# A change to a kernel

A Trainium2 kernel in raw Bass. Each change is traced through the code before it is run; then its result is given, and at the end why.

## The inputs

From the reference program:

~~~python
D_MODEL = 2048
BATCH = 1
SEQ = 256
DEPTH = 2
D_CONV = 512
D_HGRN = 768
D_RET = 768
D_MIX = D_CONV + D_HGRN + D_RET
CONV_WIDTH = 31
HGRN_HEAD_DIM = 128
HGRN_HEADS = D_HGRN // HGRN_HEAD_DIM
RET_HEAD_DIM = 128
RET_HEADS = D_RET // RET_HEAD_DIM
CHUNK = 64
D_FF = 4 * D_MODEL
ROPE_BASE = 10000.0
LN_EPS = 1e-5
DEEPNORM_ALPHA = (2.0 * DEPTH) ** 0.25
DEEPNORM_BETA = (8.0 * DEPTH) ** -0.25
SPLITS = (D_CONV, D_CONV,
          D_HGRN, D_HGRN, D_HGRN, D_HGRN,
          D_RET, D_RET, D_RET, D_RET)
D_IN = sum(SPLITS)
HEAD_DIM = 128
GRID_W = 64
NA_HEADS = 6
NA_WIN_H = 8
NA_WIN_W = 16
DN_HEADS = 6
DN_CONV = 5
DN_CHUNK = 64
MEM_HEADS = 4
MEM_LEN = 256
DIFF_HEADS = 6
DIFF_VDIM = 2 * HEAD_DIM
Q_BLOCK = 128
ROPE_THETA = 10000.0
EPS = 1e-6
N_EVEN = (DEPTH + 1) // 2
N_ODD = DEPTH // 2
NA_W = NA_HEADS * HEAD_DIM
DN_W = DN_HEADS * HEAD_DIM
MEM_W = MEM_HEADS * HEAD_DIM
DIFF_W = DIFF_HEADS * DIFF_VDIM
MIX_W = NA_W + DN_W + MEM_W
def setup_inputs(seed=0):
    out = dict(first_inputs(seed))
    for name, value in second_inputs(seed + 1).items():
        if name != "x":
            out[name + "_2"] = value
    return out
def setup_inputs(seed=0):
    import zlib
    import numpy as np
    out = dict(_drawn_inputs(seed))
    spreads = {}
    factors = {'b_dw': 5.812,
     'conv_ln_g': 8.0,
     'conv_ln_b': 8.0,
     'hgrn_lb': 8.0,
     'hgrn_norm_g': 8.0,
     'ret_gn_g': 8.0,
     'ret_gn_b': 8.0,
     'mem_norm_g_2': 8.0,
     'na_q_norm_2': 8.0,
     'na_k_norm_2': 8.0,
     'na_rpb_2': 8.0,
     'dn_dt_bias_2': 8.0,
     'dn_out_norm_2': 3.271,
     'e_mem_q_norm_2': 8.0,
     'e_mem_k_norm_2': 8.0,
     'df_q_norm_2': 7.211,
     'df_k_norm_2': 8.0,
     'df_subln_2': 12.714,
     'o_mem_q_norm_2': 8.0,
     'o_mem_k_norm_2': 8.0}
    for name, (base, spread) in spreads.items():
        noise = np.random.default_rng([zlib.crc32(name.encode()), seed]).standard_normal(out[name].shape)
        drawn = base * np.exp(spread * noise) if base else spread * noise
        out[name] = __import__('jax').numpy.asarray(drawn.astype(out[name].dtype))
    for name, factor in factors.items():
        out[name] = (out[name] * factor).astype(out[name].dtype)
    return out
~~~

## The kernel

This version passes the check below. Parts that the changes do not touch are left out, as marked.

~~~python
import math
import numpy as np
import concourse.bass as bass
from concourse import mybir
F32 = mybir.dt.float32
F32R = mybir.dt.float32r
I32 = mybir.dt.int32
ACT = mybir.ActivationFunctionType
ALU = mybir.AluOpType
AX_X = mybir.AxisListType.X
P = 128
SEQ = 256
TT = SEQ // P
D = 2048
KT = D // P
NC = 512
# ... lines 17 to 19 left out
HD = 128
HALF = HD // 2
HW = HEADS * HD
CONV_C = 512
CONV_W = 31
D_IN = 2 * CONV_C + 8 * HW
# ... lines 26 to 28 left out
BLOCKS = 8
KB = KT // BLOCKS
AHEAD = 6
class Count:
    def __init__(self, sem, made=0):
        self.sem = sem
        self.made = self.first = made
        self.seen = {}
    def up(self, n=1):
        self.made += n
        return self.sem, n
    def now(self):
        return self.sem, self.made
    def next(self, who, n=1):
        self.seen[who] = self.seen.get(who, self.first) + n
        return self.sem, self.seen[who]
# ... lines 45 to 75 left out
        "c_rope": rope.reshape(SEQ, HD),
        "c_window": np.concatenate([window, window], 0)[:, ::-1].copy(),
        "c_pairs": np.ascontiguousarray((lev + lev.transpose(2, 1, 0)).reshape(P, 7 * P)),
    }
def set_up(nc, dram, out):
    k = Core()
    k.nc, k.dram, k.out = nc, dram, out
    k.at = {}
    def sb(name, address, shape, dtype=F32):
        size = 4 * int(np.prod(shape[1:]))
        return nc.alloc_sbuf_tensor_at("sb_" + name, shape, dtype, offset=base + address)
    def small(name, shape, dtype=F32):
        at = k.small
        k.small += (4 * int(np.prod(shape[1:])) + 31) // 32 * 32
        assert k.small <= k.small_end, name
        return sb(name, at, shape, dtype)
    k.sb, k.sb_small = sb, small
    K = 1024
    base = k.base = 33 * 512
    k.raw = sb("raw", 0, [P, BLOCKS, KB, NC])
    k.w_lo = sb("w_lo", 0, [P, BLOCKS, KB, NC], F32R)
    k.w_hi = sb("w_hi", 32 * K, [P, BLOCKS, KB, NC], F32R)
    k.x = sb("x", 64 * K, [P, TT, D])
    k.a_hi = sb("a_hi", 80 * K, [P, KT, SEQ], F32R)
    k.a_lo = sb("a_lo", 96 * K, [P, KT, SEQ], F32R)
    k.scratch = 80 * K
    k.p0 = 112 * K
    k.proj = sb("proj", k.p0, [P, TT, D_IN])
    k.f_hi = sb("f_hi", k.p0, [P, KT, SEQ], F32R)
    k.f_lo = sb("f_lo", k.p0 + 16 * K, [P, KT, SEQ], F32R)
    k.relu = sb("relu", k.p0 + 32 * K, [P, 2, TT, NC])
    k.relu2 = sb("relu2", k.p0 + 40 * K, [P, 2, TT, NC])
    t0 = 168 * K
    k.square = sb("square", t0, [P, 4, P])
    k.ident, k.tri, k.tri_t, k.ones = (k.square[:, n, :] for n in range(4))
    k.small, k.small_end = t0 + 2 * K, t0 + 4 * K
    k.stats = small("stats", [P, TT, D // NC, 6])
    k.mv = small("mv", [P, TT, 2])
    k.rstd = small("rstd", [P, TT])
    k.eps = small("eps", [P, 2])
    k.warm = small("warm", [P, 1])
    k.mixer_small = k.small
    k.cos = sb("cos", t0 + 4 * K, [P, TT, HALF])
    k.sin = sb("sin", t0 + 4 * K + 512, [P, TT, HALF])
    k.inv_freq = sb("inv_freq", t0 + 33 * K, [P, HALF])
    k.turns = sb("turns", t0 + 33 * K + 256, [P, TT, HALF])
    k.pos_i = sb("pos_i", t0 + 33 * K + 768, [P, TT], I32)
    k.pos_f = sb("pos_f", t0 + 33 * K + 800, [P, TT])
    k.gain = sb("gain", t0 + 5 * K, [P, D])
    k.shift = sb("shift", t0 + 13 * K, [P, D])
    k.t1 = t0 + 5 * K
    k.t2 = t0 + 21 * K
    k.ps_unit = nc.alloc_psum_tensor("ps_unit", [P, 2, TT, NC], F32)
    k.ps = nc.alloc_psum_tensor("ps_mix", [P, 4, NC], F32)
    def count(*names):
        return (Count(nc.alloc_semaphore(name)) for name in names)
    def later(made, *earlier):
        for old in earlier:
            k.taken_over.append((old, made))
        return (Count(old.sem, made) for old in earlier)
    k.count, k.later, k.taken_over = count, later, []
    k.raw_ready = [nc.alloc_semaphore(f"raw_ready{j}") for j in range(BLOCKS)]
    k.hi_ready = nc.alloc_semaphore("hi_ready")
    k.lo_ready = nc.alloc_semaphore("lo_ready")
    k.block_done = nc.alloc_semaphore("block_done")
    k.evacuated = nc.alloc_semaphore("evacuated")
    k.block0 = dict.fromkeys(("sp", "act", "dve", "pe", "pool"), 0)
    k.relu2_ready = nc.alloc_semaphore("relu2_ready")
    k.f_turned = nc.alloc_semaphore("f_turned")
    k.f_lo_ready = nc.alloc_semaphore("f_lo_ready")
# ... lines 146 to 152 stand in the diff
    return k
def sp_units(sp, k, weights, units, column=0):
    first = k.block0["sp"]
    k.block0["sp"] += units * BLOCKS
# ... lines 157 to 162 stand in the diff
        sp.wait_ge(k.block_done, b0 + (s * BLOCKS + j + 1))
        sp.dma_start(k.raw[:, j], w[:, KB * j:KB * (j + 1), bass.ds(column, NC)]).then_inc(k.raw_ready[j], 16)
def act_split(act, k, b0, c):
    j = c % BLOCKS
    act.wait_ge(k.raw_ready[j], b0 * 2 + 16 * (c // BLOCKS + 1))
    k.nc.scalar.activation(k.w_hi[:, j], k.raw[:, j], ACT.Copy).then_inc(k.hi_ready, 1)
def dve_split(dve, k, b0, c):
    j = c % BLOCKS
    dve.wait_ge(k.hi_ready, b0 + (c + 1))
    k.nc.vector.tensor_tensor(k.w_lo[:, j], k.raw[:, j], k.w_hi[:, j].bitcast(F32), ALU.subtract).then_inc(k.lo_ready, 1)
def pe_block(pe, k, b0, c, hi, lo):
    s, j = c // BLOCKS % 2, c % BLOCKS
    if j == 0:
        pe.wait_ge(k.evacuated, b0 + (c + BLOCKS))
    pe.wait_ge(k.lo_ready, b0 + (c + 1))
    for n in range(KB):
        kt = KB * j + n
        for t in range(TT):
            tokens = slice(t * P, (t + 1) * P)
            acc = k.ps_unit[:, s, t, :]
            w_hi, w_lo = k.w_hi[:, j, n, :], k.w_lo[:, j, n, :]
            k.nc.tensor.matmul(acc, hi[:, kt, tokens], w_hi, start=kt == 0, stop=False)
            k.nc.tensor.matmul(acc, hi[:, kt, tokens], w_lo, start=False, stop=False)
            last = k.nc.tensor.matmul(acc, lo[:, kt, tokens], w_hi, start=False, stop=kt == KT - 1)
    last.then_inc(k.block_done, 1)
def pe_units(pe, k, units, tile=None):
    first = k.block0["pe"]
    k.block0["pe"] += units * BLOCKS
    pairs = units // 2
    if tile:
        pe_turn_start(pe, k, tile)
        for c in range(2 * BLOCKS):
            if c < BLOCKS:
                pe_turn_step(pe, k, tile, c)
            pe_block(pe, k, first, c, k.a_hi, k.a_lo)
        first += 2 * BLOCKS
        pairs -= 1
    if pairs:
        with pe.Fori(0, pairs) as i:
            for c in range(2 * BLOCKS):
                pe_block(pe, k, i * (2 * BLOCKS) + first, c, k.a_hi, k.a_lo)
def split_units(eng, k, who, split, units, take=None, last=False):
    first = k.block0[who]
    k.block0[who] += units * BLOCKS
    pairs = units // 2
    def pair(b0, i, ending):
        for s in range(2):
            for c in range(AHEAD, AHEAD + BLOCKS):
                if take and c == AHEAD + BLOCKS - 1:
                    take(b0, s, i)
                if not (ending and s == 1 and c >= BLOCKS):
                    split(eng, k, b0, s * BLOCKS + c)
    loops = pairs - 1 if last else pairs
    if loops:
        with eng.Fori(0, loops) as i:
            pair(i * (2 * BLOCKS) + first, i, False)
    if last:
        pair(first + loops * 2 * BLOCKS, loops, True)
def no_blocks(n):
    pass
class Meanwhile:
    def __init__(self, eng, k, who, block, units, take=None):
        self.eng, self.k, self.block, self.take = eng, k, block, take
        self.ahead = 0 if who == "pe" else AHEAD
        self.first = k.block0[who]
        k.block0[who] += units * BLOCKS
        self.done, self.blocks = 0, units * BLOCKS
    def __call__(self, n):
        for _ in range(n):
            c = self.done
# ... lines 233 to 245 left out
def wait_unit(eng, k, b0, s):
    eng.wait_ge(k.block_done, b0 + (s + 2) * BLOCKS)
def act_take_proj(act, k, column=0):
    def take(b0, s, i):
        wait_unit(act, k, b0, s)
        k.nc.scalar.activation(k.proj[:, :, bass.ds(i * (2 * NC) + (column + s * NC), NC)], k.ps_unit[:, s],
# ... lines 252 to 257 left out
def residual(dve, k, b0, u, chunk):
    wait_unit(dve, k, b0, u)
    cols = bass.ds(chunk * NC, NC)
    k.nc.vector.tensor_tensor(k.x[:, :, cols], k.x[:, :, cols], k.ps_unit[:, u % 2],
                              ALU.add).then_inc(k.evacuated, BLOCKS)
    dve.wait_ge(k.evacuated, b0 + (u + 3) * BLOCKS)
    for t in range(TT):
        last = k.nc.vector.bn_stats(k.stats[:, t, bass.ds(chunk, 1), :].rearrange("p c s -> p (c s)"), k.x[:, t, cols])
    last.then_inc(k.stats_ready, 1)
def pe_turn_bank(pe, k, tile, g):
    pe.wait_ge(*k.turn_source.next("pe"))
    if g >= 4:
        pe.wait_ge(*k.turn_lo.next("pe bank"))
    bank = k.ps[:, g % 4, :].rearrange("p (a s) -> p a s", a=KB)
    for n in range(KB):
        for t in range(TT):
            last = k.nc.tensor.transpose(bank[:, n, t * P:(t + 1) * P], tile(KB * g + n, t), k.ident)
# ... lines 275 to 287 left out
def act_turn_bank(act, k, g):
    act.wait_ge(*k.turned.next("act"))
    k.nc.scalar.activation(k.a_hi[:, KB * g:KB * (g + 1), :],
                           k.ps[:, g % 4, :].rearrange("p (a s) -> p a s", a=KB), ACT.Copy).then_inc(*k.turn_hi.up())
def act_turn(act, k):
    for g in range(BLOCKS):
        act_turn_bank(act, k, g)
def dve_turn_bank(dve, k, g):
    dve.wait_ge(*k.turn_hi.next("dve"))
    part = slice(KB * g, KB * (g + 1))
    k.nc.vector.tensor_tensor(k.a_lo[:, part, :], k.ps[:, g % 4, :].rearrange("p (a s) -> p a s", a=KB),
                              k.a_hi[:, part, :].bitcast(F32), ALU.subtract).then_inc(*k.turn_lo.up())
def dve_turn_behind(dve, k):
    def after(chunk):
        banks = range(2 * chunk - 2, 2 * chunk) if chunk else ()
        for g in (*banks, *((6, 7) if chunk == D // NC - 1 else ())):
            dve_turn_bank(dve, k, g)
    return after
def dve_turn(dve, k):
    for g in range(BLOCKS):
        dve_turn_bank(dve, k, g)
def pool_rows(pool, k, *rows):
    for row, to in zip(rows, (k.gain, k.shift)):
        pool.dma_start(to[:], row.partition_broadcast(P)).then_inc(*k.row_in.up(16))
def no_step(chunk):
    pass
def dve_layer_norm(dve, k, units, done, run=no_blocks, after=no_step):
# ... lines 315 to 322 left out
    v.reciprocal(k.rstd[:], k.rstd[:]).then_inc(*k.dve_step.up())
    dve.wait_ge(*k.row_in.next("dve", 32))
    dve.wait_ge(*k.dve_step.now())
    for c in range(D // NC):
        cols = slice(c * NC, (c + 1) * NC)
        for t in range(TT):
            last = v.scalar_tensor_tensor(k.x[:, t, cols], k.x[:, t, cols], k.mv[:, t, 0:1], k.gain[:, cols],
# ... lines 330 to 333 left out
        for t in range(TT):
            last = v.scalar_tensor_tensor(k.x[:, t, cols], k.x[:, t, cols], k.rstd[:, t:t + 1], k.shift[:, cols],
# ... lines 336 to 341 left out
def act_layer_norm(act, k):
    act_sqrt_table(k)
    act.wait_ge(*k.aggregated.next("act"))
    k.nc.scalar.activation(k.rstd[:], k.mv[:, :, 1], ACT.Sqrt, bias=k.eps[:, 0:1]).then_inc(*k.root.up())
# ... lines 346 to 349 left out
FF_GROUPS = D_FF // D
FF_UNITS = 2 * (D // NC)
def sp_feed_forward(sp, k, w1, w2):
    first = k.block0["sp"]
    k.block0["sp"] += FF_GROUPS * FF_UNITS * BLOCKS
    w2_groups = w2.rearrange("(q kt p) n -> p q kt n", kt=KT, p=P)
    w1_rows = w1.rearrange("(kt p) n -> p kt n", p=P)
    with sp.Fori(0, FF_GROUPS) as q:
        b0 = q * (FF_UNITS * BLOCKS) + first
        for u in range(FF_UNITS):
            for j in range(BLOCKS):
                rows = slice(KB * j, KB * (j + 1))
                if u < 4:
                    src = w1_rows[:, rows, bass.ds(q * D + u * NC, NC)]
                else:
                    src = w2_groups[:, bass.ds(q, 1), rows, (u - 4) * NC:(u - 3) * NC].rearrange("p q kt n -> p (q kt) n")
                sp.wait_ge(k.block_done, b0 + (u * BLOCKS + j + 1))
                sp.dma_start(k.raw[:, j], src).then_inc(k.raw_ready[j], 16)
def pe_feed_forward(pe, k, layer, tile, between=None):
    first = k.block0["pe"]
    k.block0["pe"] += FF_GROUPS * FF_UNITS * BLOCKS
    done = layer * FF_GROUPS * 4
    def turn(n, u):
        pe.wait_ge(k.relu2_ready, n + (u + 3))
        pe.wait_ge(k.f_lo_ready, n + (u + 1))
        for kt in range(4):
            bank = k.ps[:, 2 * (u % 2) + kt // 2, :].rearrange("p (a s) -> p a s", a=2)
            for t in range(TT):
                last = k.nc.tensor.transpose(bank[:, kt % 2, t * P:(t + 1) * P],
                                             k.relu2[:, u % 2, t, kt * P:(kt + 1) * P], k.ident)
# ... lines 380 to 406 left out
def act_feed_forward(act, k, layer, between=None):
    first = k.block0["act"]
    k.block0["act"] += FF_GROUPS * FF_UNITS * BLOCKS
    done = layer * FF_GROUPS * 4
    def group(q, between=None):
        b0 = q * (FF_UNITS * BLOCKS) + first
        n = q * 4 + done
        for u in range(FF_UNITS):
            for j in range(AHEAD, AHEAD + 4):
                act_split(act, k, b0, u * BLOCKS + j)
                if between:
                    between(u, j - AHEAD)
# ... lines 419 to 422 left out
            for j in range(AHEAD + 4, AHEAD + 8):
                act_split(act, k, b0, u * BLOCKS + j)
                if between:
                    between(u, j - AHEAD)
# ... lines 427 to 434 left out
def pool_feed_forward(pool, k, layer):
    first = k.block0["pool"]
    k.block0["pool"] += FF_GROUPS * FF_UNITS * BLOCKS
# ... lines 438 to 446 left out
def dve_feed_forward(dve, k, layer, between=None):
    first = k.block0["dve"]
    k.block0["dve"] += FF_GROUPS * FF_UNITS * BLOCKS
    done = layer * FF_GROUPS * 4
    def group(q, between=None):
        b0 = q * (FF_UNITS * BLOCKS) + first
        n = q * 4 + done
        for u in range(FF_UNITS):
            for j in range(AHEAD, AHEAD + 4):
                dve_split(dve, k, b0, u * BLOCKS + j)
                if between:
                    between(u, j - AHEAD)
            if 1 <= u <= 4:
                dve.wait_ge(k.f_hi_ready, n + u)
                part = slice(4 * (u - 1), 4 * u)
                k.nc.vector.tensor_tensor(k.f_lo[:, part, :], turned_unit(k, u - 1), k.f_hi[:, part, :].bitcast(F32),
                                          ALU.subtract).then_inc(k.f_lo_ready, 1)
            for j in range(AHEAD + 4, AHEAD + 8):
                if u >= 4 and j == AHEAD + 7:
                    residual(dve, k, b0, u, u - 4)
                dve_split(dve, k, b0, u * BLOCKS + j)
                if between:
                    between(u, j - AHEAD)
# ... lines 470 to 482 left out
def first_mix_tile(k):
    def tile(kt, t):
        at = P * kt if kt < 4 else HQ + P * (kt - 4) if kt < 10 else RQ + P * (kt - 10)
        return k.proj[:, t, at:at + P]
    return tile
def first_buffers(k):
# ... lines 489 to 511 left out
    k.mem = k.sb("mem", t2, [P, TT, D])
    k.mem_gain = k.sb("mem_gain", k.p0 + 48 * K, [P, D])
    k.mem_stats = k.sb_small("mem_stats", [P, TT, D // NC, 6])
# ... lines 515 to 524 left out
    count = k.count
    k.conv_pad, k.conv_gate, k.h_gate, k.h_qsilu, k.r_gate = count("conv_pad", "conv_gate", "h_gate", "h_qsilu", "r_gate")
    k.conv_weights, k.conv_gated, k.conv_turned, k.conv_back, k.conv_var = \
        count("conv_weights", "conv_gated", "conv_turned", "conv_back", "conv_var")
    k.conv_root, k.conv_linear, k.conv_done, k.h_fT, k.h_f_read = \
        count("conv_root", "conv_linear", "conv_done", "h_fT", "h_f_read")
    k.h_kx, k.h_key, k.h_qT, k.h_query, k.h_cumulated = count("h_kx", "h_key", "h_qT", "h_query", "h_cumulated")
    k.h_o, k.h_square, k.h_msq, k.h_root, k.h_gated = count("h_o", "h_square", "h_msq", "h_root", "h_gated")
    k.r_roped, k.r_rope_free, k.r_qT, k.r_q, k.r_kT = count("r_roped", "r_rope_free", "r_qT", "r_q", "r_kT")
    k.r_k, k.r_o, k.r_var, k.r_root, k.r_key_roped = count("r_k", "r_o", "r_var", "r_root", "r_key_roped")
    k.conv_tap, k.h_rel, k.h_decay, k.h_factors, k.h_scores = count("conv_tap", "h_rel", "h_decay", "h_factors", "h_scores")
    k.h_score_kept, k.r_scores, k.r_kept, k.conv_rows_in, k.conv_norm_in = \
        count("h_score_kept", "r_scores", "r_kept", "conv_rows_in", "conv_norm_in")
    k.h_gain_in, k.h_mask_in, k.r_rows_in, k.h_lb_in, k.h_softplus = \
        count("h_gain_in", "h_mask_in", "r_rows_in", "h_lb_in", "h_softplus")
    k.h_softplus2, k.h_delta, k.h_lb_log, k.h_lbT = count("h_softplus2", "h_delta", "h_lb_log", "h_lbT")
# ... lines 541 to 693 left out
def pe_hgrn(pe, k, l, run):
# ... lines 695 to 718 left out
    for t in range(TT):
        for h in range(HEADS):
            o = scores[:, t * HEADS + h, :]
            v = slice(HI + h * HD, HI + (h + 1) * HD)
# ... lines 723 to 923 left out
def pool_retention(pool, k, l):
# ... lines 925 to 927 left out
    pool.wait_ge(k.evacuated, 2 * BLOCKS + k.block0["pool"] + RV // NC * BLOCKS)
    pool_rotate(pool, k, RQ)
    pool.sem_inc(*k.r_roped.up())
    pool_rotate(pool, k, RK)
    pool.sem_inc(*k.r_key_roped.up())
# ... lines 933 to 936 left out
def pe_retention(pe, k, l, run):
# ... lines 938 to 966 left out
    pe.wait_ge(*run.evacuated((RG - HQ + NC - 1) // NC))
    o = k.ps[:, 0:3, :].rearrange("p b (a e) -> p (b a) e", a=4)
    for t in range(TT):
        for h in range(HEADS):
            v = slice(RV + h * HD, RV + (h + 1) * HD)
# ... lines 972 to 997 left out
def dve_retention(dve, k, l, run):
# ... lines 999 to 1031 left out
    dve.sem_inc(*k.turn_source.up(BLOCKS - HEADS // 2))
# ... lines 1033 to 1038 left out
    for p in range(HEADS // 2):
        y, gate = pairs_at(k.proj, RQ)(p), pairs_at(k.proj, RG)(p)
        v.tensor_tensor(y, y, gate, ALU.mult).then_inc(*k.turn_source.up())
# ... lines 1042 to 1046 left out
MW = MEM_HEADS * HD
# ... lines 1048 to 1060 left out
OQ, OK, OV, OG = (n * DIFF_W for n in range(4))
def second_buffers(k):
# ... lines 1063 to 1067 left out
    k.normed_x = k.sb("normed_x", k.p0, [P, TT, D])
# ... lines 1069 to 1137 left out
    count, later = k.count, k.later
    k.mem_in, k.gw_in, k.even_rows_in, k.dn_pairs_in = \
        count("mem_in", "gw_in", "even_rows_in", "dn_pairs_in")
    k.o_rows_in, k.dn_tv, k.dn_vs_kept, k.dn_s_done, k.dn_s_kept = \
        count("o_rows_in", "dn_tv", "dn_vs_kept", "dn_s_done", "dn_s_kept")
    k.dn_ks, k.dn_ks_kept, k.dn_qs_done, k.dn_qs_kept, k.dn_tv2 = \
        count("dn_ks", "dn_ks_kept", "dn_qs_done", "dn_qs_kept", "dn_tv2")
    k.dn_v2_kept, k.dn_o, k.dn_o_kept, k.dn_osq, k.dn_oms = count("dn_v2_kept", "dn_o", "dn_o_kept", "dn_osq", "dn_oms")
    k.dn_oroot, = count("dn_oroot")
# ... lines 1147 to 1150 left out
    k.na_bias_in, = count("na_bias_in")
# ... lines 1152 to 1160 left out
    k.dn_beta_done, k.dn_g_done, k.dn_cums, k.dn_cum_kept, k.dn_tri_g = \
        count("dn_beta_done", "dn_g_done", "dn_cums", "dn_cum_kept", "dn_tri_g")
    k.dn_row, k.dn_rel, k.dn_decay, k.dn_gate_gained, k.dn_kk = \
        count("dn_row", "dn_rel", "dn_decay", "dn_gate_gained", "dn_kk")
    k.dn_qk_kept, k.dn_off_ready, k.dn_m_done, k.dn_m_kept, k.dn_up_done = \
        count("dn_qk_kept", "dn_off_ready", "dn_m_done", "dn_m_kept", "dn_up_done")
    k.dn_up_kept, k.dn_rows_kept, k.dn_pad, k.dn_it_done, k.dn_it_kept = \
        count("dn_up_kept", "dn_rows_kept", "dn_pad", "dn_it_done", "dn_it_kept")
    k.dn_e, = count("dn_e")
# ... lines 1170 to 1176 left out
    k.d_o, k.d_sq, k.d_y, k.o_root = count("d_o", "d_sq", "d_y", "o_root")
    k.o_scaled, k.heads_rooted = count("o_scaled", "heads_rooted")
    return free
def act_rms(act, k, src, junk):
# ... lines 1181 to 1184 left out
    k.nc.scalar.activation(k.ss[:, :, 1], k.ss[:, :, 0], ACT.Sqrt, scale=1.0 / D, bias=k.eps[:, 1:2])\
# ... lines 1186 to 1201 left out
def dve_rms(dve, k, src, dst, gain, run=no_blocks, after=no_step):
# ... lines 1203 to 1206 left out
    for c in range(D // NC):
        cols = slice(c * NC, (c + 1) * NC)
        for t in range(TT):
            last = v.scalar_tensor_tensor(dst[:, t, cols], src[:, t, cols], k.ss[:, t, 1:2], gain[:, cols],
                                          ALU.mult, ALU.mult)
        last.then_inc(*k.turn_source.up(2))
        run(1)
        after(c)
def dve_memory(dve, k):
# ... lines 1216 to 1219 left out
    def between(u, j):
        c, t = divmod(j, TT)
        cols = slice(c * NC, (c + 1) * NC)
        if u == 1:
            if j == 0:
                dve.wait_ge(*k.mem_in.next("dve", 32))
            ins = v.bn_stats(k.mem_stats[:, t, c, :], k.mem[:, t, cols])
# ... lines 1227 to 1237 left out
        elif u == 4:
            ins = v.scalar_tensor_tensor(k.mem[:, t, cols], k.mem[:, t, cols], k.mem_root[:, t:t + 1], k.mem_gain[:, cols],
                                         ALU.mult, ALU.mult)
            if t == TT - 1:
                ins.then_inc(*k.turn_source.up(2))
        elif u == 5:
            dve_turn_bank(dve, k, j)
    return between
def act_memory(act, k):
    def between(u, j):
# ... lines 1248 to 1250 left out
        elif u == 5:
            act_turn_bank(act, k, j)
    return between
def pe_memory(pe, k):
    def tile(kt, t):
        return k.mem[:, t, kt * P:(kt + 1) * P]
# ... lines 1257 to 1260 left out
def pe_gate_columns(pe, k):
    pe.wait_ge(*k.gw_lo_ready.next("pe"))
    for t in range(TT):
        tokens = slice(t * P, (t + 1) * P)
        out = k.ps[:, t, 0:DN_GATES]
        for kt in range(KT):
            k.nc.tensor.matmul(out, k.a_hi[:, kt, tokens], k.gw_hi[:, kt, :], start=kt == 0, stop=False)
            k.nc.tensor.matmul(out, k.a_hi[:, kt, tokens], k.gw_lo[:, kt, :], start=False, stop=False)
            last = k.nc.tensor.matmul(out, k.a_lo[:, kt, tokens], k.gw_hi[:, kt, :], start=False, stop=kt == KT - 1)
# ... lines 1270 to 1280 left out
def act_take_columns(act, k, columns):
    def take(b0, s, i):
        wait_unit(act, k, b0, s)
        at = columns[2 * i + s]
        k.nc.scalar.activation(k.proj[:, :, at:at + NC], k.ps_unit[:, s], ACT.Copy).then_inc(k.evacuated, BLOCKS)
    return take
def act_take_memory(act, k):
    def take(b0, s, i):
        wait_unit(act, k, b0, s)
        k.nc.scalar.activation(k.kv[:, :, bass.ds(i * (2 * NC) + s * NC, NC)], k.ps_unit[:, s],
                               ACT.Copy).then_inc(k.evacuated, BLOCKS)
    return take
def pe_attention(pe, k, maps, arrays, run=no_blocks, apart=0):
    tensor = k.nc.tensor
    _, att_e, att_t = arrays
    def turn(n):
# ... lines 1297 to 1299 left out
        for t in range(TT):
            for kt in range(TT):
                last = tensor.transpose(k.ps[:, 2, kt * SEQ + t * P:kt * SEQ + (t + 1) * P],
                                        att_e[:, n % 2, t, kt * P:(kt + 1) * P], k.ident)
        last.then_inc(*k.at_t.up())
    def weigh(n):
# ... lines 1306 to 1309 left out
        for t in range(TT):
            for kt in range(TT):
                last = tensor.matmul(k.ps[:, 3, t * HD:(t + 1) * HD], att_t[:, n % 2, kt, t * P:(t + 1) * P], value(kt),
                                     start=kt == 0, stop=kt == TT - 1)
# ... lines 1314 to 1387 left out
def even_maps(k):
    def cols(buffer, at):
        return lambda t: buffer[:, t, at:at + HD]
    maps = [(k.na_t[:, h, :], k.na_t[:, HEADS + h, :], from_last_column(k.na_bias[:, h]),
             cols(k.proj, NV + h * HD), cols(k.proj, NG + h * HD), cols(k.proj, NQ + h * HD)) for h in range(HEADS)]
    m0 = 2 * HEADS
    return maps + [(k.na_t[:, m0 + h, :], k.na_t[:, m0 + MEM_HEADS + h, :], None,
                    cols(k.kv, MW + h * HD), cols(k.proj, MG + h * HD), cols(k.proj, MQ + h * HD))
# ... lines 1396 to 1507 left out
def pe_even_inputs(pe, k, run):
# ... lines 1509 to 1528 left out
    for part in range(3):
# ... lines 1530 to 1533 left out
        if part == 0:
# ... lines 1535 to 1537 left out
            for t in range(TT):
                for at, n, square, gates in ((0, HEADS, k.tri, dirs(0)), (HEADS, HEADS, k.tri_t, dirs(1)),
                                             (DIRS, DIRS, k.ones, slice(0, DIRS))):
# ... lines 1541 to 1674 left out
def dirs(d):
    return slice(d * HEADS, (d + 1) * HEADS)
def late(d):
    return slice((1 - d) * P, (2 - d) * P)
# ... lines 1679 to 1760 left out
def pe_delta(pe, k):
# ... lines 1762 to 1771 left out
    for t in range(TT):
# ... lines 1773 to 1780 left out
        tokens = slice(t * P, (t + 1) * P)
        for x, which in ((0, 1), (2, 0)):
            for h in range(HEADS):
                last = tensor.matmul(key_products(k, t)[:, x + h // 4, h % 4 * P:(h % 4 + 1) * P], k.dn_t[:, 1, h, tokens],
                                     k.dn_t[:, which, h, tokens], start=True, stop=True)
# ... lines 1786 to 1790 left out
    def group(count, kept, g, left, right, turn=False):
# ... lines 1792 to 1801 left out
        last.then_inc(*count.up())
# ... lines 1803 to 1853 left out
def dve_delta(dve, k):
# ... lines 1855 to 1863 left out
        at = 2 * g % HEADS
# ... lines 1865 to 1940 left out
    ins.then_inc(*k.turn_source.up(BLOCKS))
def even_mix_tile(k):
    def tile(kt, t):
        at = NQ + P * kt if kt < HEADS else DG + P * (kt - HEADS) if kt < 2 * HEADS else MQ + P * (kt - 2 * HEADS)
# ... lines 1945 to 1948 left out
def odd_mem_maps(k):
    def cols(buffer, at):
        return lambda t: buffer[:, t, at:at + HD]
    return [(turned_head(k.proj, MQ, h), turned_head(k.kv, 2 * MW, h), None, cols(k.kv, 3 * MW + h * HD),
             cols(k.proj, MG + h * HD), cols(k.proj, MG + h * HD)) for h in range(MEM_HEADS)]
# ... lines 1954 to 1964 left out
def rotate_in_place(own, k, which, at, step, tiles=range(TT), run=no_blocks):
# ... lines 1966 to 1996 left out
def act_odd_attention(act, k, run):
# ... lines 1998 to 2055 left out
    for h in range(0, HEADS, 2):
        cols = k.proj[:, :, OG + h * 2 * HD:OG + (h + 2) * 2 * HD]
        a.activation(cols, cols, ACT.Silu).then_inc(*k.o_gate_done.up())
# ... lines 2059 to 2069 left out
def pe_odd_attention(pe, k, run):
# ... lines 2071 to 2085 left out
    for n in range(HEADS + 2):
# ... lines 2087 to 2095 left out
        if 1 <= n <= HEADS:
# ... lines 2097 to 2099 left out
            for t in range(TT):
                for kt in range(TT):
                    last = tensor.transpose(k.ps[:, 2, kt * SEQ + t * P:kt * SEQ + (t + 1) * P],
                                            k.att_e[:, (n - 1) % 2, t, kt * P:(kt + 1) * P], k.ident)
            last.then_inc(*k.d_t.up())
        if n >= 2:
# ... lines 2106 to 2111 left out
            for t in range(TT):
                for kt in range(TT):
                    last = tensor.matmul(k.ps[:, 3, t * 2 * HD:(t + 1) * 2 * HD], k.att_t[:, h % 2, kt, t * P:(t + 1) * P],
                                         k.proj[:, kt, OV + h * 2 * HD:OV + (h + 1) * 2 * HD], start=kt == 0, stop=kt == TT - 1)
# ... lines 2116 to 2119 left out
def dve_odd_attention(dve, k, run):
# ... lines 2121 to 2158 left out
    rotate_in_place(v, k, 0, OQ, step, run=run).then_inc(*k.o_queries.up())
    run(57 - run.done)
    dve_divide(dve, k, SS_K, DIFF_MAPS)
    scale_heads(k, k.proj, OK, DIFF_MAPS, SS_K, 1).then_inc(*k.o_scaled.up())
    step(scale_heads(k, k.proj, OK, DIFF_MAPS, SS_K, 0))
    run(2)
    rotate_in_place(v, k, 1, OK, step, tiles=(0,), run=run).then_inc(*k.o_keys.up())
    run(71 - run.done)
    for n in range(HEADS + 2):
        run(2)
        if 1 <= n <= HEADS:
            m = 2 * (n - 1)
            e0, e1 = k.att_e[:, (n - 1) % 2], k.att_s[:, (n - 1) % 2]
            dve.wait_ge(*k.d_e.next("dve"))
            step(v.reciprocal(k.att_sum[:, m:m + 2, :], k.att_sum[:, m:m + 2, :]))
            step(v.tensor_scalar(k.att_sum[:, m + 1, :], k.att_sum[:, m + 1, :], k.lam[:, 2:3], None, ALU.mult))
            for t in range(TT):
                last = v.tensor_scalar(e1[:, t, :], e1[:, t, :], k.att_sum[:, m + 1, t:t + 1], None, ALU.mult)
            step(last)
            for t in range(TT):
                last = v.scalar_tensor_tensor(e0[:, t, :], e0[:, t, :], k.att_sum[:, m, t:t + 1], e1[:, t, :],
                                              ALU.mult, ALU.subtract)
            last.then_inc(*k.d_a.up())
        run(1)
        if n < HEADS:
            dve.wait_ge(*k.d_s.next("dve"))
            v.tensor_reduce(k.att_max[:, 2 * n:2 * n + 2, :], k.ps[:, 0:2, :].rearrange("p m (t s) -> p m t s", t=TT),
                            AX_X, ALU.max, negate=True).then_inc(*k.d_max.up())
        if n >= 2:
            h = n - 2
            dve.wait_ge(*k.d_sq.next("dve"))
            v.tensor_tensor(k.proj[:, :, OV + h * 2 * HD:OV + (h + 1) * 2 * HD], k.ps[:, 3, :].rearrange("p (t e) -> p t e", t=TT),
                            k.o_subln[:].unsqueeze(1).to_broadcast([P, TT, 2 * HD]), ALU.mult).then_inc(*k.d_y.up())
    dve.wait_ge(*k.o_root.next("dve"))
    step(v.reciprocal(k.o_ss[:], k.o_ss[:]))
    step(v.tensor_scalar(k.o_ss[:], k.o_ss[:], 1.0 - LAM_INIT, None, ALU.mult))
    run.rest()
    dve.wait_ge(*k.d_y.now())
    for h in range(HEADS):
        if h % 2 == 0:
            dve.wait_ge(*k.o_gate_done.next("dve"))
        cols = slice(h * 2 * HD, (h + 1) * 2 * HD)
        for t in range(TT):
            y, gate = k.proj[:, t, OV:OV + DIFF_W][:, cols], k.proj[:, t, OG:OG + DIFF_W][:, cols]
            last = v.scalar_tensor_tensor(y, y, k.o_ss[:, t, h:h + 1], gate, ALU.mult, ALU.mult)
        last.then_inc(*k.turn_source.up(1 + (BLOCKS - HEADS) * (h == HEADS - 1)))
def odd_mix_tile(k):
    def tile(kt, t):
        at = OV + P * kt if kt < DIFF_MAPS else MG + P * (kt - DIFF_MAPS)
        return k.proj[:, t, at:at + P]
    return tile
CONV_UNITS = 2 * CONV_C // NC
IN_UNITS, OUT_UNITS, MEM_UNITS = D_IN // NC, D // NC, 4 * MW // NC
ODD_UNITS = 4 * DIFF_W // NC
DELTA_UNITS = 4 * HW // NC
FIRST_SUMS = DEPTH * (OUT_UNITS + FF_GROUPS * OUT_UNITS)
EVEN_COLUMNS = [MQ, MG, 0, NC, 2 * NC, 5 * NC, 4 * NC, 3 * NC]
def x_tile(k):
    return lambda kt, t: k.x[:, t, kt * P:(kt + 1) * P]
def rows_tile(buffer):
    return lambda kt, t: buffer[:, t, kt * P:(kt + 1) * P]
def tokens(ap):
    return ap.rearrange("(t p) d -> p t d", p=P)
def two_blocks_kernel(nc, dram, out):
    k = set_up(nc, dram, out)
    first_buffers(k)
    second_buffers(k)
    d = dram
    with nc.Block() as block:
# ... lines 2228 to 2236 stand in the diff
            sp_units(sp, k, d["o_w_mem_kv_2"][0], MEM_UNITS // 2)
            sp_units(sp, k, d["e_w_in_2"][0], DELTA_UNITS, DQ)
            for at in EVEN_COLUMNS:
                sp_unit(sp, k, d["e_w_in_2"][0], 0, k.block0["sp"], 0, at if at < MQ else at + W_MEM - MQ)
                k.block0["sp"] += BLOCKS
            sp_units(sp, k, d["e_w_out_2"][0], OUT_UNITS)
            sp_units(sp, k, d["o_w_in_2"][0], IN_UNITS - ODD_UNITS, MQ)
            sp_units(sp, k, d["o_w_in_2"][0], ODD_UNITS)
            sp_units(sp, k, d["o_w_out_2"][0], OUT_UNITS)
            for c in range(OUT_UNITS):
                sp.wait_ge(k.stats_ready, FIRST_SUMS + OUT_UNITS + c + 1)
                cols = slice(c * NC, (c + 1) * NC)
                sp.dma_start(tokens(k.out[0])[:, :, cols], k.x[:, :, cols]).then_inc(*k.stored.up(16))
            sp.wait_ge(*k.stored.now())
        @block.gpsimd
        def _(pool):
            pool.sem_inc(k.relu2_ready, 2)
            nc.gpsimd.memset(k.eps[:, 0:1], LN_EPS)
            nc.gpsimd.memset(k.eps[:, 1:2], EPS).then_inc(*k.eps_set.up())
            with nc.allow_non_contiguous_dma(reason="positions"):
                pool.dma_start(k.pos_i[:], d["positions"].rearrange("a (t p) -> p (a t)", p=P)).then_inc(*k.pos_in.up(16))
            pool.dma_start(k.inv_freq[:], d["c_inv_freq"][0].partition_broadcast(P)).then_inc(*k.pos_in.up(16))
            for l in range(DEPTH):
                if l:
                    pool.wait_ge(*k.turned.next("pool", BLOCKS))
                pool_first_rows(pool, k, l)
                pool_hgrn(pool, k)
                pool_retention(pool, k, l)
                pool.wait_ge(*k.turned.next("pool", BLOCKS if l else 2 * BLOCKS))
                pool_rows(pool, k, d["ln1_g"][l], d["ln1_b"][l])
                pool.wait_ge(*k.turned.next("pool", BLOCKS))
                pool_rows(pool, k, d["ln2_g"][l], d["ln2_b"][l])
                if l == DEPTH - 1:
                    pool.dma_start(k.mem[:], tokens(d["mem_2"][0])).then_inc(*k.mem_in.up(16))
                    pool.dma_start(k.mem_gain[:], d["mem_norm_g_2"].partition_broadcast(P)).then_inc(*k.mem_in.up(16))
                k.block0["pool"] += (IN_UNITS + OUT_UNITS) * BLOCKS
                pool_feed_forward(pool, k, l)
            pool.wait_ge(*k.normed.next("pool", BLOCKS))
            pool_rows(pool, k, d["e_ln_g_2"][0])
            with nc.allow_non_contiguous_dma(reason="24 columns"):
                gates = d["e_w_in_2"][0].rearrange("(kt p) n -> p kt n", p=P)[:, :, W_GATES:W_GATES + DN_GATES]
                pool.dma_start(k.gw_raw[:], gates).then_inc(*k.gw_in.up(16))
            pool.wait_ge(*k.turned.next("pool", 2 * BLOCKS))
            pool_even_rows(pool, k)
            pool_delta(pool, k)
            pool.wait_ge(*k.turned.next("pool", BLOCKS))
            pool_rows(pool, k, d["o_ln_g_2"][0])
            pool.wait_ge(*k.turned.next("pool", BLOCKS))
            pool_odd_rows(pool, k)
            pool_odd_attention(pool, k)
        @block.scalar
# ... lines 2288 to 2296 stand in the diff
                if l == 0:
                    act_positions(act, k)
                act_hgrn(act, k, l, run)
                act_retention(act, k, l, run)
                act_turn(act, k)
                split_units(act, k, "act", act_split, OUT_UNITS)
                act_layer_norm(act, k)
                act_turn(act, k)
                act_feed_forward(act, k, l, act_memory(act, k) if l == DEPTH - 1 else None)
                if l < DEPTH - 1:
                    act_layer_norm(act, k)
            run = Meanwhile(act, k, "act", act_split, MEM_UNITS, act_take_memory(act, k))
            run(1)
            act_layer_norm(act, k)
            run(10)
            act.wait_ge(*k.normed.next("act", BLOCKS))
            act_rms(act, k, k.x, k.normed_x)
            run(6)
            act_gate_split(act, k)
            run.rest()
            act_turn(act, k)
            split_units(act, k, "act", act_split, DELTA_UNITS, act_take_proj(act, k, DQ))
            run = Meanwhile(act, k, "act", act_split, IN_UNITS - DELTA_UNITS, act_take_columns(act, k, EVEN_COLUMNS))
            act_even_inputs(act, k, run)
            act_even_attention(act, k)
            act_delta(act, k)
            act_turn(act, k)
            split_units(act, k, "act", act_split, OUT_UNITS)
            act_root_mean_square(act, k)
            act_turn(act, k)
            split_units(act, k, "act", act_split, IN_UNITS - ODD_UNITS, act_take_proj(act, k, MQ))
            act_odd_attention(act, k, Meanwhile(act, k, "act", act_split, ODD_UNITS, act_take_proj(act, k)))
            act_turn(act, k)
            split_units(act, k, "act", act_split, OUT_UNITS, last=True)
        @block.vector
        def _(dve):
# ... lines 2333 to 2345 stand in the diff
                if l == 0:
                    dve_positions(dve, k)
                dve_conv(dve, k, l, run)
                dve_hgrn(dve, k, l, run)
                dve_retention(dve, k, l, run)
                dve_turn(dve, k)
                split_units(dve, k, "dve", dve_split, OUT_UNITS, dve_take_residual(dve, k))
                dve_layer_norm(dve, k, OUT_UNITS, k.turn_source, after=dve_turn_behind(dve, k))
                dve_scale_residual(dve, k)
                dve_feed_forward(dve, k, l, dve_memory(dve, k) if l == DEPTH - 1 else None)
                if l < DEPTH - 1:
                    dve_layer_norm(dve, k, FF_GROUPS * OUT_UNITS, k.turn_source, after=dve_turn_behind(dve, k))
            run = Meanwhile(dve, k, "dve", dve_split, MEM_UNITS)
            dve_layer_norm(dve, k, FF_GROUPS * OUT_UNITS, k.normed, run)
            run(14 - run.done)
            dve.wait_ge(*k.row_in.next("dve", 16))
            dve_rms(dve, k, k.x, k.normed_x, k.gain, run)
            run(20 - run.done)
            dve_gate_split(dve, k)
            run.rest()
            dve_turn(dve, k)
            split_units(dve, k, "dve", dve_split, DELTA_UNITS)
            dve_gate_columns(dve, k)
            dve_even_inputs(dve, k, Meanwhile(dve, k, "dve", dve_split, IN_UNITS - DELTA_UNITS))
            dve_even_attention(dve, k)
            dve_delta(dve, k)
            dve_turn(dve, k)
            split_units(dve, k, "dve", dve_split, OUT_UNITS, dve_take_residual(dve, k))
            dve.wait_ge(*k.row_in.next("dve", 16))
            dve_mean_square(dve, k, OUT_UNITS)
            dve_rms(dve, k, k.x, k.normed_x, k.gain, after=dve_turn_behind(dve, k))
            split_units(dve, k, "dve", dve_split, IN_UNITS - ODD_UNITS)
            dve_odd_attention(dve, k, Meanwhile(dve, k, "dve", dve_split, ODD_UNITS))
            dve_turn(dve, k)
            split_units(dve, k, "dve", dve_split, OUT_UNITS, dve_take_residual(dve, k), last=True)
        @block.tensor
        def _(pe):
            pe.sem_inc(k.block_done, BLOCKS)
            pe.sem_inc(k.f_turned, 2)
            pe.wait_ge(*k.consts_in.next("pe", 16))
            for l in range(DEPTH):
                pe_units(pe, k, CONV_UNITS, x_tile(k))
                run = Meanwhile(pe, k, "pe", pe_block, IN_UNITS - CONV_UNITS)
                pe_conv(pe, k, l, run)
                pe_hgrn(pe, k, l, run)
                pe_retention(pe, k, l, run)
                pe_units(pe, k, OUT_UNITS, first_mix_tile(k))
                pe_feed_forward(pe, k, l, x_tile(k), pe_memory(pe, k) if l == DEPTH - 1 else None)
            pe_turn_end(pe, k)
            pe_units(pe, k, MEM_UNITS)
            pe_units(pe, k, DELTA_UNITS, rows_tile(k.normed_x))
            pe_gate_columns(pe, k)
            pe_even_inputs(pe, k, Meanwhile(pe, k, "pe", pe_block, IN_UNITS - DELTA_UNITS))
            pe_even_attention(pe, k)
            pe_delta(pe, k)
            pe_units(pe, k, OUT_UNITS, even_mix_tile(k))
            pe_units(pe, k, IN_UNITS - ODD_UNITS, rows_tile(k.normed_x))
            pe_odd_attention(pe, k, Meanwhile(pe, k, "pe", pe_block, ODD_UNITS))
            pe_units(pe, k, OUT_UNITS, odd_mix_tile(k))
    for old, made in k.taken_over:
        assert old.made == made, old.sem
INPUTS = ("x", "positions", "w_in", "w_dw", "b_dw", "conv_ln_g", "conv_ln_b", "hgrn_lb", "hgrn_norm_g", "ret_gn_g", "ret_gn_b",
          "w_out", "ln1_g", "ln1_b", "w_ff1", "w_ff2", "ln2_g", "ln2_b", "mem_2", "mem_norm_g_2", "e_ln_g_2", "e_w_in_2",
          "e_w_mem_kv_2", "e_w_out_2", "na_q_norm_2", "na_k_norm_2", "na_rpb_2", "dn_conv_w_2", "dn_a_log_2", "dn_dt_bias_2",
          "dn_out_norm_2", "e_mem_q_norm_2", "e_mem_k_norm_2", "o_ln_g_2", "o_w_in_2", "o_w_mem_kv_2", "o_w_out_2",
          "df_q_norm_2", "df_k_norm_2", "df_lambda_2", "df_subln_2", "o_mem_q_norm_2", "o_mem_k_norm_2")
def kernel(**inputs):
    import concourse.bacc as bacc
    from concourse.bass_utils import run_bass_kernel_spmd
    nc = bacc.Bacc("TRN2", target_bir_lowering=False, num_devices=1)
# ... lines 2416 to 2420 left out
    out = nc.dram_tensor("out_0_dram", (1, SEQ, D), F32, kind="ExternalOutput").ap()
# ... lines 2422 to 2424 left out
~~~

## The check

Each version is built for the chip and then run in the instruction-level simulator with its race detector on. The run must end, and the outputs must be finite and agree with the reference within bounds. A version can fail by a data race, a semaphore race, a deadlock, NaN or inf, wrong values, a read of memory that it has not written, or a refusal by the build. The simulator fills memory that was never written with NaN and refuses most reads of bytes that still belong to an earlier tile. The race detector takes semaphore waits and drains, with what follows from them, as order. Queue order serves between TensorE's matmuls and transposes, except in the row-tile case below; on another engine it does not order a compute instruction's write after an earlier compute instruction's read, whatever the distance. It also counts as data races, when nothing orders them, two engines on one PSUM bank and 32-partition quadrant, reads included; two matmuls from different row tiles of one tiling mode into one bank and quadrant; and two Pool instructions in which different Q7 cores both read or both write the same 16 partitions, the cores being counted from each operand's start partition. A wait on an engine's compute instruction covers its earlier compute instructions. Most reads of SBUF or PSUM bytes last written under another tensor's name are refused, padding included.

## Change 1, to the kernel above

~~~diff
--- before.py
+++ after.py
@@ -146,7 +146,8 @@
     k.f_hi_ready = nc.alloc_semaphore("f_hi_ready")
     k.stats_ready = nc.alloc_semaphore("stats_ready")
     k.stats_units = 0
-    k.consts_in, k.x_in, k.row_in, k.eps_set, k.turn_source = count("consts_in", "x_in", "row_in", "eps_set", "turn_source")
+    k.consts_in, k.row_in, k.eps_set, k.turn_source = count("consts_in", "row_in", "eps_set", "turn_source")
+    k.x_in = [Count(nc.alloc_semaphore(f"x_in{c}")) for c in range(D // NC)]
     k.turned, k.turn_hi, k.turn_lo, k.pos_in, k.angles = count("turned", "turn_hi", "turn_lo", "pos_in", "angles")
     k.rotary, k.aggregated, k.root, k.normed, k.dve_step = count("rotary", "aggregated", "root", "normed", "dve_step")
     k.act_step, k.pool_step, k.stored = count("act_step", "pool_step", "stored")
@@ -157,6 +158,16 @@
     with sp.Fori(0, units // 2) as i:
         for s in range(2):
             sp_unit(sp, k, weights, 0, i * (2 * BLOCKS) + first, s, i * (2 * NC) + (column + s * NC))
+def sp_first_units(sp, k, x, weights):
+    w = weights.rearrange("(kt p) n -> p kt n", p=P)
+    for c in range(CONV_UNITS // 2 * BLOCKS):
+        j, at = c % BLOCKS, c // BLOCKS * NC
+        if c % 2 == 0 and c // 2 < D // NC:
+            cols = slice(c // 2 * NC, (c // 2 + 1) * NC)
+            sp.dma_start(k.x[:, :, cols], tokens(x)[:, :, cols]).then_inc(*k.x_in[c // 2].up(16))
+        sp.wait_ge(k.block_done, c + 1)
+        sp.dma_start(k.raw[:, j], w[:, KB * j:KB * (j + 1), at:at + NC]).then_inc(k.raw_ready[j], 16)
+    k.block0["sp"] += CONV_UNITS // 2 * BLOCKS
 def sp_unit(sp, k, weights, row, b0, s, column):
     w = weights[row:row + D, :].rearrange("(kt p) n -> p kt n", p=P)
     for j in range(BLOCKS):
@@ -2228,9 +2239,12 @@
         @block.sync
         def _(sp):
             sp.dma_start(k.square[:], d["c_square"].rearrange("p (a b) -> p a b", a=4)).then_inc(*k.consts_in.up(16))
-            sp.dma_start(k.x[:], tokens(d["x"][0])).then_inc(*k.x_in.up(16))
+            sp_first_units(sp, k, d["x"][0], d["w_in"][0])
             for l in range(DEPTH):
-                sp_units(sp, k, d["w_in"][l], IN_UNITS)
+                if l == 0:
+                    sp_units(sp, k, d["w_in"][l], IN_UNITS - CONV_UNITS // 2, CONV_UNITS // 2 * NC)
+                else:
+                    sp_units(sp, k, d["w_in"][l], IN_UNITS)
                 sp_units(sp, k, d["w_out"][l], OUT_UNITS)
                 sp_feed_forward(sp, k, d["w_ff1"][l], d["w_ff2"][l])
             sp_units(sp, k, d["e_w_mem_kv_2"][0], MEM_UNITS // 2)
@@ -2288,9 +2302,13 @@
         def _(act):
             for c in range(AHEAD):
                 act_split(act, k, 0, c)
+                act_turn_bank(act, k, c)
+            for g in range(AHEAD, BLOCKS):
+                act_turn_bank(act, k, g)
             act.wait_ge(*k.eps_set.next("act"))
             for l in range(DEPTH):
-                act_turn(act, k)
+                if l:
+                    act_turn(act, k)
                 split_units(act, k, "act", act_split, CONV_UNITS, act_take_proj(act, k))
                 run = Meanwhile(act, k, "act", act_split, IN_UNITS - CONV_UNITS, act_take_proj(act, k, HQ))
                 act_conv(act, k, l, run)
@@ -2333,13 +2351,14 @@
             dve.sem_inc(k.evacuated, 2 * BLOCKS)
             dve.sem_inc(k.f_lo_ready, 2)
             dve.wait_ge(*k.consts_in.next("dve", 16))
-            dve.wait_ge(*k.x_in.next("dve", 16))
-            nc.vector.memset(k.rstd[:], 0.0).then_inc(*k.turn_source.up(BLOCKS))
-            for c in range(AHEAD):
-                dve_split(dve, k, 0, c)
+            for g in range(BLOCKS):
+                if g % 2 == 0:
+                    dve.wait_ge(*k.x_in[g // 2].next("dve", 16))
+                    dve.sem_inc(*k.turn_source.up(2))
+                if g < AHEAD:
+                    dve_split(dve, k, 0, g)
+                dve_turn_bank(dve, k, g)
             for l in range(DEPTH):
-                if l == 0:
-                    dve_turn(dve, k)
                 dve_scale_residual(dve, k)
                 split_units(dve, k, "dve", dve_split, CONV_UNITS)
                 run = Meanwhile(dve, k, "dve", dve_split, IN_UNITS - CONV_UNITS)
~~~

### Trace

1. The diff, hunk by hunk.
   - `set_up`: `x_in` leaves `count(...)`. `k.x_in` becomes a list of `D // NC` = 4 Counts, a net of three more semaphores.
   - New `sp_first_units`: writes `k.x` in column chunks and `k.raw[:, j]`, waits on `block_done`, raises `x_in[c // 2]` and `raw_ready[j]`, and moves `block0["sp"]`.
   - Sync block: one x DMA is replaced by `sp_first_units`. Layer 0's `sp_units` gets `IN_UNITS - CONV_UNITS // 2` units, starting at column `CONV_UNITS // 2 * NC`.
   - Scalar block: `act_turn_bank(act, k, c)` is interleaved with the six early splits, then banks 6 and 7 follow. `act_turn` runs only for l > 0.
   - Vector block: the memset of `rstd` that carried `turn_source.up(8)` goes. Four `sem_inc(turn_source, 2)` follow the chunk waits, and splits 0 to 5 interleave with turn banks 0 to 7. The old `dve_turn` goes.

2. Does each chunk of x arrive before its transposes? PE bank g reads `tile(KB * g + n, t)` with KB = 2, so columns 256g to 256g+255, which lie in 512-column chunk g // 2. DVE waits for `x_in[g // 2]` to reach 16 at g = 0, 2, 4, 6 and then adds 2 to `turn_source`. PE waits for 1, 2, ..., 8, one per bank. Banks 0 and 1 follow chunk 0, banks 4 and 5 chunk 2, banks 6 and 7 chunk 3. Each chunk has its own semaphore, so the DMA page's warning in the Trainium skill about two in-flight DMAs on one semaphore does not bite. The total of `turn_source` is still 8.

3. Does anything need the removed `memset(k.rstd)`? The printed first use is `activation(k.rstd[:], k.mv[:, :, 1], ACT.Sqrt, ...)`, a full write of [P, 2], before `reciprocal` reads it. The memset only carried an increment. The replacement `sem_inc` publishes DMA data that DVE has waited for, with no DVE write behind it. That closes the question.

4. Can ACT and DVE block each other in the new order? ACT does split c, which needs `raw_ready[c]`, then turn bank c, which needs `turned`. DVE does split g, which needs `hi_ready` g+1, then turn bank g, which needs `turn_hi`. Both engines follow split 0, bank 0, split 1, bank 1, up to bank 5, then banks 6 and 7. Before the change too, all eight banks came before split 6. The body of `pe_turn_step` is left out, but its banks precede any block needing split 6 under the old order as well. SP issues x chunks at c = 0, 2, 4, 6, all with `block_done` waits of at most 8, and PE raises `block_done` by 8 at its start. No cycle appears in this phase.

5. How many weight units does SP now load for layer 0? `CONV_UNITS = 2 * CONV_C // NC` = 1024 // 512 = 2. The range in `sp_first_units` is `CONV_UNITS // 2 * BLOCKS` = 1 * 8 = 8, so c runs 0 to 7: j = c, `at` = 0, one unit at columns 0 to 511. All four x chunks go out. `block0["sp"]` becomes 8.

6. What does the following `sp_units` do? `D_IN` = 1024 + 8 * 768 = 7168, the sum of the reference's SPLITS, so `IN_UNITS` = 14 and the call passes units = 14 - 1 = 13. Its first lines take `first` = 8 and add 13 * 8 = 104, so `block0["sp"]` = 112. The loop is `with sp.Fori(0, units // 2) as i:`, and 13 // 2 = 6 trips of two units each.
   - Trip 0: b0 = 8, columns 512 and 1024, waits of 9 to 24.
   - Trip 3: b0 = 56, columns 3584 and 4096.
   - Trip 5: b0 = 88, columns 5632 and 6144, waits of 89 to 104.
   
   The last unit covers columns 6144 to 6655. The unit at column 6656 is never loaded. The total is 1 + 12 = 13 units, where 14 were loaded before.

7. Do the consumers expect 14? PE runs `pe_units(..., CONV_UNITS)` and then a `Meanwhile` over `IN_UNITS - CONV_UNITS`, which is 2 + 12 = 14 units or 112 blocks. ACT and DVE cover the same number. For block 104 (unit 13, j = 0), `act_split` waits on `raw_ready[0]` for 16 * (13 + 1) = 224. Thirteen loads of slot 0 have raised it to 208.

8. Could the next load, from `w_out`, fill the gap and give wrong values instead? The next `sp_units` starts with `first` = 112 and waits for `block_done` >= 112 + 1 = 113. `block_done` is 8 plus finished blocks. With 13 units of data, PE can finish at most blocks 0 to 103, giving at most 8 + 104 = 112. Reaching 113 needs block 104, which needs `lo_ready` 105, hence `hi_ready` 105, hence `raw_ready[0]` at 224, hence the very DMA SP withholds. The missing unit would have waited for 105, a value reached. The skipped unit therefore closes a cycle: SP waits for PE, PE for DVE, DVE for ACT, ACT for SP's DMA.

9. Can anything else raise these semaphores? In the printed lines `raw_ready` is raised only by SP's weight DMAs, and `block_done` only by `pe_block`, PE's opening 8 and the feed-forward, which comes after this point on PE's queue. No other source breaks the cycle.

10. Remaining places. `k.x[:, :, cols]` against `tokens(x)[:, :, cols]` has matching shapes [128, 2, 512] with a contiguous last dim, which is legal for a DMA. Columns `i * 1024 + 512 + s * 512` stay below 7168. Three further semaphores against the 256 on the core that the Trainium skill's architecture overview gives are not totalled here. No unordered access shows up before the stall.

11. Weighing. The odd unit count of 13 against `units // 2` is certain on every schedule and is met in layer 0's input projection, before any output is written. The semaphore total, not counted here, is only a possibility. The forecast is that all engines stall at unit 13 of layer 0, with SP at `block_done` 113 and ACT at `raw_ready[0]` 224.

Verdict before the run: it deadlocks (chance of passing: 3 in 100).

### Result

The version deadlocked.

~~~text
DeadlockException: Deadlock detected!
simulate(): machine quiescent with 52 timeline(s) still parked — deadlock:
  core 0 I-11521: parked on SemWait { wait: SyncWait { sync_type: semaphore, id: 168, ant_name: Some("r_k"), wait_mode: sem_ge_imm, wait_value: Some(1), wait_reg: None }, receive_overhead_ns: 29 }
  core 0 I-24867: parked on SemWait { wait: SyncWait { sync_type: semaphore, id: 110, ant_name: Some("block_done"), wait_mode: sem_ge_reg, wait_value: None, wait_reg: Some("SP_tmp_341") }, receive_overhead_ns: 0 }
  core 0 I-2686: parked on SemWait { wait: SyncWait { sync_type: semaphore, id: 125, ant_name: Some("turned"), wait_mode: sem_ge_imm, wait_value: Some(16), wait_reg: None }, receive_overhead_ns: 8 }
[cut]
~~~

## Trying a fix

Step 6 found it: 13 units give six pairs. SP's parked `block_done` wait fits step 8; its register value is not printed. `r_k` at 1 and `turned` at 16 are likely downstream; the message is cut. The repair needs an even remainder: the prologue takes both convolution units.

~~~diff
--- before.py
+++ after.py
@@ -161,5 +161,5 @@
 def sp_first_units(sp, k, x, weights):
     w = weights.rearrange("(kt p) n -> p kt n", p=P)
-    for c in range(CONV_UNITS // 2 * BLOCKS):
+    for c in range(CONV_UNITS * BLOCKS):
         j, at = c % BLOCKS, c // BLOCKS * NC
         if c % 2 == 0 and c // 2 < D // NC:
@@ -168,5 +168,5 @@
         sp.wait_ge(k.block_done, c + 1)
         sp.dma_start(k.raw[:, j], w[:, KB * j:KB * (j + 1), at:at + NC]).then_inc(k.raw_ready[j], 16)
-    k.block0["sp"] += CONV_UNITS // 2 * BLOCKS
+    k.block0["sp"] += CONV_UNITS * BLOCKS
 def sp_unit(sp, k, weights, row, b0, s, column):
     w = weights[row:row + D, :].rearrange("(kt p) n -> p kt n", p=P)
@@ -2243,5 +2243,5 @@
             for l in range(DEPTH):
                 if l == 0:
-                    sp_units(sp, k, d["w_in"][l], IN_UNITS - CONV_UNITS // 2, CONV_UNITS // 2 * NC)
+                    sp_units(sp, k, d["w_in"][l], IN_UNITS - CONV_UNITS, CONV_UNITS * NC)
                 else:
                     sp_units(sp, k, d["w_in"][l], IN_UNITS)
~~~

The prologue issues 16 blocks, with waits 1 to 16 and columns 0 and 512. The loop then takes 12 units in six full trips from column 1024, the last at 6656, so 14 units are loaded and the base stays 112. The guard still limits x to four chunks. The left-out turn code could hide an order fault behind the interleaved banks, but the printed waits and counts match, so a pass is likely. Chance of passing: 91 in 100.

The patched version passed the check.

The pass confirms that an even remainder removes the deadlock and that the interleaved banks hide no fault that the simulator reports; the patched version was not run on a chip. The patch cures the fault: 2 + 12 units are loaded, nothing is ordered more tightly, and the change keeps its four x chunks and interleaved turn. The placing of `r_k` and the forecast's worry over the turn code guessed at left-out lines.

## Why change 1 failed

The deciding rule comes from the code: `with sp.Fori(0, units // 2) as i:` handles no remainder, while `units * BLOCKS` moves the cursor over every unit asked for. Before the change layer 0 passed `IN_UNITS` = 14, an even count, so cursor and loads agreed. A chip would hang too (not run), as the Trainium skill's page on debugging hangs lists unsatisfiable semaphore waits as a cause.

The trace in hindsight. Steps 6, 7 and 8 decided it, and their numbers recount correctly. Step 11 overstates with "all engines stall at unit 13 of layer 0": Pool splits no weight unit, and the wait parked on `turned` at 16 fits its printed `pool.wait_ge(*k.turned.next("pool", BLOCKS if l else 2 * BLOCKS))` in layer 0. Step 9's claim about `block_done` in the feed-forward, and step 4's about `pe_turn_step`, rest on left-out lines. The result does not name where ACT is parked in the part printed. The patched version keeps the four `x_in` semaphores and the interleaved turn, which settles the open points of steps 4 and 10 for the build and the simulator.

To carry over. When a load loop is split into a prologue and a remainder, check the unit count against helpers that use `units // 2`: an odd count drops a unit while the block cursor still advances over it.
